# A change to a kernel

A Trainium2 kernel in Tile. Each change is traced through the code before it is run; then its result is given, and at the end why.

## The inputs

From the reference program:

~~~python
D_MODEL = 1024
BATCH = 1
SEQ = 256
DEPTH = 2
GRID_W = 64
CTX_LEN = 256
ATTN_HEADS = 4
ATTN_HEAD_DIM = 64
ATTN_V_DIM = 2 * ATTN_HEAD_DIM
ATTN_WIDTH = ATTN_HEADS * ATTN_V_DIM
QK_WIDTH = ATTN_HEADS * 2 * ATTN_HEAD_DIM
POOL_WINDOWS = (2, 4, 8, 16)
POOL_WIDTH = D_MODEL // 4
POOL_GROUP = POOL_WIDTH // len(POOL_WINDOWS)
CONV_WIDTH = D_MODEL // 4
CONV_KERNEL = 31
CONV_PAD = CONV_KERNEL // 2
MIX_WIDTH = ATTN_WIDTH + POOL_WIDTH + CONV_WIDTH
IN_WIDTH = 2 * QK_WIDTH + ATTN_WIDTH + POOL_WIDTH + 2 * CONV_WIDTH
SPLITS = (QK_WIDTH, 2 * QK_WIDTH, 2 * QK_WIDTH + ATTN_WIDTH,
          2 * QK_WIDTH + ATTN_WIDTH + POOL_WIDTH,
          2 * QK_WIDTH + ATTN_WIDTH + POOL_WIDTH + CONV_WIDTH)
FFN_HIDDEN = ((8 * D_MODEL + 3 * 256 - 1) // (3 * 256)) * 256
ROPE_THETA = 10000.0
EPS = 1e-6
BLOCK_Q = 128
HEAD_DIM = 64
MLA_HEADS = D_MODEL // 2 // HEAD_DIM
MLA_NOPE = 64
MLA_ROPE = 32
MLA_QK = MLA_NOPE + MLA_ROPE
MLA_V = HEAD_DIM
Q_BLOCK = 128
def setup_inputs(seed=0):
    out = dict(first_inputs(seed))
    for name, value in second_inputs(seed + 1).items():
        if name != "x":
            out[name + "_2"] = value
    return out
def setup_inputs(seed=0):
    import zlib
    import numpy as np
    out = dict(_drawn_inputs(seed))
    spreads = {}
    factors = {'norm1_g': 6.968,
     'q_norm_g': 8.0,
     'k_norm_g': 8.0,
     'lambda_q1': 4.4,
     'lambda_k1': 7.047,
     'subln_g': 7.154,
     'pool_scale': 8.0,
     'conv_dw_b': 8.0,
     'conv_ln_g': 8.0,
     'conv_ln_b': 8.0,
     'norm2_g': 5.604,
     'attn_norm_2': 6.51,
     'g_cq_2': 8.0,
     'g_ckv_2': 8.0,
     'g_mla_q_2': 8.0,
     'g_mla_k_2': 8.0,
     'g_dil_q_2': 8.0,
     'g_dil_k_2': 8.0,
     'ffn_norm_2': 2.938,
     'conv_b_2': 6.028,
     'lambda_q2': 8.0}
    for name, (base, spread) in spreads.items():
        noise = np.random.default_rng([zlib.crc32(name.encode()), seed]).standard_normal(out[name].shape)
        drawn = base * np.exp(spread * noise) if base else spread * noise
        out[name] = __import__('jax').numpy.asarray(drawn.astype(out[name].dtype))
    for name, factor in factors.items():
        out[name] = (out[name] * factor).astype(out[name].dtype)
    return out
~~~

## The kernel

This version passes the check below. Parts that the changes do not touch are left out, as marked.

~~~python
import math
from contextlib import ExitStack, nullcontext
import numpy as np
import concourse.bass as bass
import concourse.tile as tile
from concourse import mybir
F32 = mybir.dt.float32
F32R = mybir.dt.float32r
BF16 = mybir.dt.bfloat16
I32 = mybir.dt.int32
AF = mybir.ActivationFunctionType
ALU = mybir.AluOpType
AX = mybir.AxisListType
PSUM = mybir.MemoryType.PSUM if hasattr(mybir, "MemoryType") else bass.MemoryType.PSUM
DRAM = bass.MemoryType.DRAM
P = 128
D = 1024
KD = D // P
SEQ = 256
DEPTH = 2
GRID_W = 64
H1, HD = 4, 64
FF = 2816
NF = FF // P
EPS = 1e-6
CONV_K = 31
CPAD = CONV_K // 2
MH, MQK, MNOPE, MROPE = 8, 96, 64, 32
QL, KVL = 384, 256
DH = 8
THETA = 10000.0
MAGIC = float(0x5F3759DF)
RND = float(1.5 * 2 ** 23)
NEG = -1.0e30
LAG = 2
TAPS = 1.4
C_ID, C_COS, C_SIN, C_INVF, C_SELC, C_SELB, NCONST = 0, 128, 256, 384, 400, 402, 402 + 256
def _bucket(rel):
    nb, n = 16, np.abs(rel)
    max_exact = nb // 2
    large = max_exact + (
        np.log(np.maximum(n, 1).astype(np.float32) / np.float32(max_exact)) / np.float32(math.log(1024 / max_exact))
        * np.float32(nb - max_exact)
    ).astype(np.int32)
    large = np.minimum(large, nb - 1)
    return (rel > 0).astype(np.int32) * nb + np.where(n < max_exact, n, large)
def _constants():
    k = np.zeros((P, NCONST), np.float32)
    k[:, C_ID:C_ID + P] = np.eye(P, dtype=np.float32)
    t = np.arange(SEQ)
    half = HD // 2
    inv = np.float32(THETA) ** (-np.arange(0, half, 2, dtype=np.float32) / np.float32(half))
    ang = np.concatenate(
        [(t // GRID_W).astype(np.float32)[:, None] * inv, (t % GRID_W).astype(np.float32)[:, None] * inv], axis=-1)
    cos, sin = np.cos(ang).astype(np.float32), np.sin(ang).astype(np.float32)
    ci = np.repeat(cos, 2, axis=1)
    si = np.stack([-sin, sin], axis=-1).reshape(SEQ, HD)
    for tt in range(2):
        k[:, C_COS + tt * HD:C_COS + (tt + 1) * HD] = ci[tt * P:(tt + 1) * P]
        k[:, C_SIN + tt * HD:C_SIN + (tt + 1) * HD] = si[tt * P:(tt + 1) * P]
    mh = MROPE // 2
    k[:, C_INVF:C_INVF + mh] = np.float32(THETA) ** (-np.arange(mh, dtype=np.float32) / np.float32(mh))
    for s in range(2):
        for r in (s, s + 2):
            k[r, C_SELC + s] = 1.0
            k[r, C_SELB + s * P:C_SELB + (s + 1) * P] = 1.0
    band = np.zeros((SEQ, 4, SEQ), np.float32)
    for g, w in enumerate((2, 4, 8, 16)):
# ... lines 69 to 77 left out
    one[32] = np.where(cnt > 0, np.log(np.maximum(cnt, 1)), NEG)
    return {"k_main": k, "k_band": band.reshape(2, P, 4 * SEQ), "k_one": one}
class _Space:
    pass
class _Kernel:
    def __init__(self, ctx, tc, io, out):
        self.tc, self.nc, self.io, self.out = tc, tc.nc, io, out
# ... lines 85 to 87 left out
        pool = lambda name, bufs, **kw: ctx.enter_context(tc.tile_pool(name=name, bufs=bufs, **kw))
# ... lines 89 to 104 left out
    def nm(self, s):
        self.n += 1
        return f"{s}{self.n}"
    def A8(self, shape, dt=F32):
        return self.big.tile(shape, dt, tag="A8", name=self.nm("a8_"))
    def S4(self, shape, dt=F32):
        return self.s4.tile(shape, dt, tag="S4", name=self.nm("s4_"))
    def S2(self, shape, dt=F32):
        return self.s2.tile(shape, dt, tag="S2", name=self.nm("s2_"))
    def sm(self, n, dt=F32):
        assert n <= 32
        t = self.small.tile([P, 32], dt, tag="sm", name=self.nm("sm_"))
        return t[:, :n]
    def bank(self, pool="aux"):
        return getattr(self, pool).tile([P, 512], F32, tag=pool, name=self.nm(f"{pool}_"))
    def dma(self, dst, src):
        last = self.last
        with self.tc.issue_after(last) if last is not None else nullcontext():
            i = self.nc.sync.dma_start(dst, src)
        self.last = getattr(i, "ins", i)
    def mm(self, o, lhsT, rhs, start=True, stop=True):
        self.nc.tensor.matmul(o, lhsT, rhs, start=start, stop=stop)
    def rstd(self, ss, n, inv_d):
        g = self.nc.gpsimd
        v, y = self.sm(n), self.sm(n)
        g.tensor_scalar(v, ss, float(inv_d), EPS, op0=ALU.mult, op1=ALU.add)
        g.tensor_tensor(y, v, self.mhalf[:, :n], op=ALU.pow)
        return y
    def rstd8(self, ss, n, inv_d, extra=1.0):
        v_ = self.nc.vector
        v, y, a = self.sm(n), self.sm(n), self.sm(n)
        v_.tensor_scalar(v, ss, float(inv_d), EPS, op0=ALU.mult, op1=ALU.add)
        v_.tensor_scalar(y.bitcast(I32), v.bitcast(I32), -0.5, MAGIC, op0=ALU.mult, op1=ALU.add)
        for it in range(3):
            v_.scalar_tensor_tensor(a, y, -0.5, y, op0=ALU.mult, op1=ALU.mult)
            v_.tensor_mul(a, a, v)
            v_.scalar_tensor_tensor(y, a, 1.5, y, op0=ALU.add, op1=ALU.mult)
        if extra != 1.0:
            v_.tensor_scalar(y, y, float(extra), None, op0=ALU.mult)
        return y
    def pop(self, n=1):
        for _ in range(min(n, len(self.later))):
            self.later.pop(0)()
    def flush(self):
        self.pop(len(self.later))
    def load(self, view, a, b):
        n = a * b
        raw = self.wraw.tile([P, 1024], F32, tag="raw", name=self.nm("raw_"))
        self.dma(raw[:, :n].rearrange("p (a b) -> p a b", a=a), view)
        return raw
    def piece(self, view, a, b):
        nc = self.nc
        n = a * b
        raw = self.load(view, a, b)
        hl = self.whl.tile([P, 2, 1024], F32R, tag="hl", name=self.nm("hl_"))
        nc.scalar.copy(hl[:, 0, :n], raw[:, :n])
        nc.vector.tensor_sub(hl[:, 1, :n], raw[:, :n], hl[:, 0, :n].bitcast(F32))
        hi = hl[:, 0, :n].rearrange("p (a b) -> p a b", a=a)
        lo = hl[:, 1, :n].rearrange("p (a b) -> p a b", a=a)
        return hi, lo
    def wview(self, w, k0, nk, c0, c1):
        return w[k0 * P:(k0 + nk) * P, c0:c1].rearrange("(k p) c -> p k c", p=P)
    def dense(self, stat, nk, w, c0, c1, toks, evac, splits=None, kpp=None, early=False):
        n = c1 - c0
        splits = splits or [(0, n)]
        kpp = kpp or max(1, 1024 // n)
        banks = {(t, j): self.bank("acc") for t in toks for j in range(len(splits))}
        for k0 in range(0, nk, kpp):
            kn = min(kpp, nk - k0)
            hi, lo = self.piece(self.wview(w, k0, kn, c0, c1), kn, n)
            for t in toks:
                for kk in range(kn):
                    k = k0 + kk
                    for j, (s0, s1) in enumerate(splits):
                        o = banks[t, j][:, :s1 - s0]
                        self.mm(o, stat(0, k, t), hi[:, kk, s0:s1], start=(k == 0), stop=False)
                        self.mm(o, stat(0, k, t), lo[:, kk, s0:s1], start=False, stop=False)
                        self.mm(o, stat(1, k, t), hi[:, kk, s0:s1], start=False, stop=(k == nk - 1))
                if early and k0 == 0:
                    self.flush()
                if k0 + kn == nk:
                    for j, (s0, s1) in enumerate(splits):
                        evac(t, j, banks[t, j][:, :s1 - s0])
            if k0 + kn < nk:
                self.pop(-(-len(self.later) * kpp // (nk - k0 - kn)))
            yield
    def transpose4(self, srcs, rows=P):
        b = self.bank()
        for j, s in enumerate(srcs):
            self.nc.tensor.transpose(b[:rows, j * P:(j + 1) * P], s, self.ident)
        return b[:rows, :len(srcs) * P].rearrange("p (j t) -> p j t", t=P)
    def setup(self):
        nc, io = self.nc, self.io
        km = self.cst.tile([P, NCONST], F32, tag="km", name="km")
        nc.scalar.dma_start(km, io["k_main"])
        rows = self.S2([16, P])
        self.dma(rows[0:8, :], io["c"].rearrange("o (k p) -> (o k) p", p=P))
        self.dma(rows[8:16, :], io["c_ctx"].rearrange("(k p) -> k p", p=P))
        self.ident = km[:, C_ID:C_ID + P]
        self.cosI = km[:, C_COS:C_COS + P].rearrange("p (t d) -> p t d", t=2)
        self.sinS = km[:, C_SIN:C_SIN + P].rearrange("p (t d) -> p t d", t=2)
        self.invf = km[:, C_INVF:C_INVF + 16]
        self.selc = km[0:4, C_SELC:C_SELC + 2]
        self.selb = [km[0:4, C_SELB + s * P:C_SELB + (s + 1) * P] for s in range(2)]
        self.mean_w = self.cst.tile([P, P], F32, tag="mean_w", name="mean_w")
        nc.gpsimd.memset(self.mean_w, 1.0 / 256.0)
        self.mean_c = self.mean_w[:, 0:1]
        self.ones = self.cst.tile([P, P], F32, tag="ones", name="ones")
        nc.gpsimd.memset(self.ones, 1.0)
        self.mhalf = self.cst.tile([P, 32], F32, tag="mhalf", name="mhalf")
        nc.gpsimd.memset(self.mhalf, -0.5)
        b = self.bank()
        nc.tensor.transpose(b[:, :16], rows, self.ident[:16, :16])
        cc, th, si = self.sm(16), self.sm(16), self.sm(16)
        nc.vector.tensor_copy(cc, b[:, :16])
        nc.scalar.activation(th, cc, AF.Tanh, scale=0.5)
        nc.vector.tensor_scalar(cc, cc, 0.5, None, op0=ALU.mult)
        nc.vector.scalar_tensor_tensor(si, th, 1.0, cc, op0=ALU.add, op1=ALU.mult)
        self.cs = self.cst.tile([P, KD, 4], F32R, tag="cs", name="cs")
        self.csf = self.cst.tile([P, KD, 2], F32, tag="csf", name="csf")
        v = si.rearrange("p (s k) -> p k s", s=2)
        nc.vector.tensor_copy(self.csf, v)
        nc.vector.tensor_copy(self.cs[:, :, 0:2], v)
        nc.vector.tensor_sub(self.cs[:, :, 2:4], v, self.cs[:, :, 0:2].bitcast(F32))
    def columns(self, items, tag):
        nc = self.nc
        n = max(r + ap.shape[0] for r, ap, _ in items)
        rows = self.setp.tile([n, P], F32, tag=f"rows{tag[:3]}", name=self.nm("rows"))
        if any(ap.shape[1] < P for _, ap, _ in items):
            nc.gpsimd.memset(rows, 0.0)
        for r, ap, c in items:
            self.dma(rows[r:r + ap.shape[0], c:c + ap.shape[1]], ap)
        def turn():
            b = self.bank()
            nc.tensor.transpose(b[:, :n], rows, self.ident[:n, :n])
            cols = self.lay.tile([P, n], F32, tag=tag, name=self.nm(tag))
            nc.vector.tensor_copy(cols, b[:, :n])
            return cols
        return turn
    def ada_bias(self, l, part, dst):
        self.dma(dst, self.io["b_mod"][l:l + 1, part * D:(part + 1) * D].partition_broadcast(P))
    def ada_rows_native(self, l, part):
        banks = [self.bank("acc") for _ in range(2)]
# ... lines 248 to 275 left out
    def ada_sums(self, l, part, streams):
        accs = {s: self.S4([P, D]) for s in streams}
        for k in range(KD):
            raw = self.load(self.wview(self.io["w_mod"][l], k, 1, part * D, (part + 1) * D), 1, D)
            for s in streams:
                c = self.csf[:, k, s:s + 1]
                if k == 0:
                    self.nc.vector.tensor_scalar(accs[s], raw, c, None, op0=ALU.mult)
                else:
                    self.nc.vector.scalar_tensor_tensor(accs[s], raw, c, accs[s], op0=ALU.mult, op1=ALU.add)
            yield
        self._accs = accs
    def rows_to_cols(self, dst, bcol):
        rows, sel = self._rows
        for n in range(2):
            b = self.bank()
            for j in range(4):
                self.mm(b[:, 2 * j:2 * j + 2], rows[n][:, j * P:(j + 1) * P], sel)
            self.nc.vector.tensor_tensor(
                dst[:, 4 * n:4 * n + 4, :], b[:, 0:8].rearrange("p (k s) -> p k s", s=2),
                bcol[:, 4 * n:4 * n + 4].unsqueeze(2).to_broadcast([P, 4, 2]), op=ALU.add)
    def sums_to_cols(self, dst, bcol):
        for s, acc in self._accs.items():
            b = self.bank()
            for j in range(KD):
                self.mm(b[:, j:j + 1], acc[:, j * P:(j + 1) * P], self.ones[:, 0:1])
            self.nc.vector.tensor_add(dst[:, :, s], b[:, 0:KD], bcol)
    def rows_to_gates(self, gates):
        rows, _ = self._rows
        for n in range(2):
            for s, g in enumerate(gates):
                b = self.bank()
                self.mm(b, self.selb[s], rows[n])
                self.nc.vector.tensor_add(g[:, n * 512:(n + 1) * 512], g[:, n * 512:(n + 1) * 512], b)
    def sums_to_gates(self, gates):
        for s, acc in self._accs.items():
            for n in range(2):
                b = self.bank()
                self.mm(b, self.ones, acc[:, n * 512:(n + 1) * 512])
                self.nc.vector.tensor_add(
                    gates[s][:, n * 512:(n + 1) * 512], gates[s][:, n * 512:(n + 1) * 512], b)
    def gate(self, l, part, slot):
        g = self.gatep.tile([P, D], F32, tag=f"gate{slot}", name=self.nm("gate"), bufs=1)
        self.ada_bias(l, part, g)
        return g
    def half_square(self, x, h, ss):
        junk = self.junkp.tile([P, 512], BF16, tag="junk", name=self.nm("jk"))
        self.nc.scalar.activation(
            junk, x[:, h * 512:(h + 1) * 512], AF.Square, scale=D ** -0.5, accum_out=ss[:, h:h + 1])
    def mean_square(self, x):
        ss = self.sm(2)
        for h in range(2):
            self.half_square(x, h, ss)
        return self.halves_rstd(ss)
    def halves_rstd(self, ss, y=None):
        g, v, y = self.nc.gpsimd, self.sm(1), self.sm(1) if y is None else y
        g.tensor_scalar(v, ss[:, 0:1], ss[:, 1:2], EPS, op0=ALU.add, op1=ALU.add)
        g.tensor_tensor(y, v, self.mhalf[:, :1], op=ALU.pow)
        return y
    def parts(self, T):
        if T > 256:
            return [self.A8([P, 4, T], F32R) for _ in range(2)]
        t = self.A8([P, 2, 4, T], F32R)
        return [t[:, 0], t[:, 1]]
    def norm_out(self, T):
        if T <= 256:
            ts = [self.A8([P, 2, 4, T], F32R) for _ in range(2)]
            return [[t[:, 0], t[:, 1]] for t in ts]
        return [[self.A8([P, 4, T], F32R) for _ in range(2)] for _ in range(2)]
    def norm_front(self, x):
        xs, r = self.S4([P, D]), self.mean_square(x)
        for h in range(2):
            cs = slice(h * 512, (h + 1) * 512)
            self.nc.vector.tensor_scalar(xs[:, cs], x[:, cs], r, None, op0=ALU.mult)
        return xs
    def norm_back(self, x, t, G, S, out, halves=(0, 1)):
        nc = self.nc
        i = t * P
        for h in halves:
# ... lines 355 to 362 left out
            else:
# ... lines 364 to 372 left out
                nc.vector.tensor_sub(lo, tmp, hi.bitcast(F32))
    def norm_T(self, res, toks, G, S, out, scaled=True):
        for t in toks:
            self.norm_back(self.norm_front(res(t)) if scaled else res(t), t, G, S, out)
    def norm_step(self, res, G, S, out):
        def done(t):
            xs = self.norm_front(res(t))
            self.later.append(lambda: self.norm_back(xs, t, G, S, out))
        return done
# ... lines 382 to 390 left out
        def products(dst, h, hi, lo, c0, c1):
            for j in range(2):
                o = dst[j][:, c0:c1]
                for kk in range(4):
                    wh, wl = hi[:, kk, j * P:(j + 1) * P], lo[:, kk, j * P:(j + 1) * P]
                    self.mm(o, wh, hT[0][h][:, kk, c0:c1], start=(h == 0 and kk == 0), stop=False)
                    self.mm(o, wh, hT[1][h][:, kk, c0:c1], start=False, stop=False)
                    self.mm(o, wl, hT[0][h][:, kk, c0:c1], start=False, stop=(h == 1 and kk == 3))
# ... lines 399 to 415 left out
    def glu(self, T):
        nc = self.nc
        def act(f, g, u, hi, lo):
            th = self.S2([P, T])
            nc.scalar.activation(th, g, AF.Tanh, scale=0.5)
            nc.vector.scalar_tensor_tensor(th, th, 1.0, g, op0=ALU.add, op1=ALU.mult)
            nc.vector.scalar_tensor_tensor(th, th, 0.5, u, op0=ALU.mult, op1=ALU.mult)
            nc.scalar.copy(hi, th)
            nc.vector.tensor_sub(lo, th, hi.bitcast(F32))
        return act
# ... lines 426 to 506 left out
    def setup1(self, l):
        nc, io = self.nc, self.io
        lam_init = 0.8 - 0.6 * math.exp(-0.3 * l)
        rows = lambda ap: ap.rearrange("(k p) -> k p", p=P)
        it, r, at = [], 0, {}
        for name, ap in (
            ("n1", rows(io["norm1_g"][l])), ("n2", rows(io["norm2_g"][l])), ("ps", rows(io["pool_scale"][l])),
            ("db", rows(io["conv_dw_b"][l])), ("lg", rows(io["conv_ln_g"][l])), ("lb", rows(io["conv_ln_b"][l])),
            ("dw", io["conv_dw_w"][l].rearrange("t (c p) -> (t c) p", p=P)), ("sg", io["subln_g"][l:l + 1, :]),
        ):
            it.append((r, ap, 0))
            at[name] = r
            r += ap.shape[0]
        for name in ("q_norm_g", "k_norm_g"):
            at[name] = r
            it.append((r, io[name][l:l + 1, :], 0))
            it.append((r, io[name][l:l + 1, :], HD))
            r += 1
        tcols = self.columns(it, f"c1_{l}")
        tbcol = self.columns([(0, rows(io["b_mod"][l]), 0)], f"cb_{l}")
        lay = lambda shape, tag: self.lay.tile(
            shape, F32, tag=tag if len(shape) == 4 and shape[1] == 2 or tag == "poolw" else f"{tag}{l}", name=f"{tag}{l}")
        gb = self.setp.tile([P, 6, HD], F32, tag="gb", name=self.nm("gb"))
        pw = lay([P, 2, P], "poolw")
        nc.gpsimd.memset(pw, 0.0)
        for j, name in enumerate(("q_norm_g", "k_norm_g", "lambda_q1", "lambda_q2", "lambda_k1", "lambda_k2")):
            self.dma(gb[:, j, :], io[name][l:l + 1, :].partition_broadcast(P))
        for g in range(4):
            o = (g % 2) * HD
            self.dma(pw[o:o + HD, g // 2, o:o + HD], io["pool_w"][l, g])
        S = _Space()
        def rest():
            cols, bcol = tcols(), tbcol()
            sg = lay([P, 1], "sg")
            nc.vector.tensor_scalar(sg, cols[:, at["sg"]:at["sg"] + 1], 1.0 - lam_init, None, op0=ALU.mult)
            ropeA, ropeB = lay([P, 2, 2, HD], "ropeA"), lay([P, 2, 2, HD], "ropeB")
            for j in range(2):
                for tt in range(2):
                    nc.vector.tensor_mul(ropeA[:, j, tt, :], self.cosI[:, tt, :], gb[:, j, :])
                    sv = self.sinS[:, tt, :].rearrange("p (i e) -> p i e", e=2)
                    gv = gb[:, j, :].rearrange("p (i e) -> p i e", e=2)
                    ov = ropeB[:, j, tt, :].rearrange("p (i e) -> p i e", e=2)
                    for e in range(2):
                        nc.vector.tensor_mul(ov[:, :, e], sv[:, :, e], gv[:, :, 1 - e])
            nc.vector.tensor_mul(gb[:, 2:4, :], gb[:, 2:4, :], gb[:, 4:6, :])
            lsum, lexp = self.sm(2), self.sm(2)
            nc.vector.tensor_reduce(lsum, gb[:, 2:4, :], AX.X, ALU.add)
            nc.scalar.activation(lexp, lsum, AF.Exp)
            nlam = lay([P, 1], "nlam")
            nc.vector.tensor_sub(nlam, lexp[:, 1:2], lexp[:, 0:1])
            nc.vector.tensor_scalar(nlam, nlam, -lam_init, None, op0=ALU.add)
            S.cols, S.bcol, S.sg, S.ropeA, S.ropeB, S.nlam = cols, bcol, sg, ropeA, ropeB, nlam
            S.col = lambda name, j=0: cols[:, at[name] + j:at[name] + j + 1]
            S.part = lambda p: bcol[:, p * KD:(p + 1) * KD]
        S.at, S.pw, S.rest = at, pw, rest
        S.mod = lay([P, 4, KD, 2], "mod")
        return S
    def modulation(self, S, l, which, gname):
        lay = lambda tag: self.lay.tile([P, 2, KD], F32, tag=f"{tag}{l}{which}", name=f"{tag}{l}{which}")
        G, Sv = lay("G"), lay("S")
        for s in range(2):
            self.nc.vector.scalar_tensor_tensor(
                G[:, s, :], S.mod[:, 2 * which + 1, :, s], 1.0, S.cols[:, S.at[gname]:S.at[gname] + KD],
                op0=ALU.add, op1=ALU.mult)
            self.nc.vector.tensor_copy(Sv[:, s, :], S.mod[:, 2 * which, :, s])
        return (lambda t: G[:, t // 2, :]), (lambda t: Sv[:, t // 2, :])
    def start(self):
        nc, io = self.nc, self.io
        rows = lambda ap: ap.rearrange("(k p) -> k p", p=P)
        cols = self.columns([(0, rows(io["norm1_g"][0]), 0), (KD, rows(io["b_mod"][0, 0:2 * D]), 0)], "c0_0")()
        nc.vector.tensor_scalar(cols[:, 2 * KD:], cols[:, 2 * KD:], 1.0, None, op0=ALU.add)
        res = [self.A8([P, 2, D]) for _ in range(2)]
        for t in range(4):
            nc.scalar.dma_start(res[t // 2][:, t % 2, :], io[("x", "ctx")[t // 2]][0, t % 2 * P:(t % 2 + 1) * P, :])
        xT = [self.A8([P, 4, 512]) for _ in range(2)]
        hT = self.norm_out(512)
        G = self.lay.tile([P, 2, KD], F32, tag="G00", name="G00")
        Sv = self.lay.tile([P, 2, KD], F32, tag="S00", name="S00")
        ps = self.bank("ob")
        banks = [[self.bank("acc") for _ in range(2)] for _ in range(2)]
        wm = io["w_mod"][0]
        def mod(c):
            rb, r = self.bank(), self.S2([4, 512])
            for half in range(2):
                hi, lo = self.piece(self.wview(wm, 4 * half, 4, D + c * 256, D + (c + 1) * 256), 4, 256)
                for kk in range(4):
                    k = 4 * half + kk
                    self.mm(rb[0:4, 0:256], self.cs[:, k, 0:4], hi[:, kk, :], start=(k == 0), stop=False)
                    self.mm(rb[0:2, 0:256], self.cs[:, k, 0:2], lo[:, kk, :], start=False, stop=(k == KD - 1))
            nc.scalar.copy(r[0:4, 0:256], rb[0:4, 0:256])
            for half in range(2):
                raw = self.load(self.wview(wm, 4 * half, 4, c * 256, (c + 1) * 256), 4, 256)
                raw = raw.rearrange("p (a b) -> p a b", a=4)
                for kk in range(4):
                    k = 4 * half + kk
                    self.mm(rb[0:2, 256:512], self.csf[:, k, :], raw[:, kk, :], start=(k == 0), stop=(k == KD - 1))
            nc.scalar.copy(r[0:2, 256:512], rb[0:2, 256:512])
            for j in range(2):
                k = 2 * c + j
                o = ps[:, 4 * k:4 * k + 4]
                self.mm(o[:, 0:2], r[0:4, j * P:(j + 1) * P], self.selc)
                nc.tensor.transpose(o[:, 2:4], r[0:2, 256 + j * P:256 + (j + 1) * P], self.ident[:2, :2])
                nc.vector.scalar_tensor_tensor(
                    G[:, :, k], o[:, 0:2], cols[:, 2 * KD + k:2 * KD + k + 1],
                    cols[:, k:k + 1].to_broadcast([P, 2]), op0=ALU.add, op1=ALU.mult)
                nc.vector.tensor_scalar(Sv[:, :, k], o[:, 2:4], cols[:, KD + k:KD + k + 1], None, op0=ALU.add)
        def turn():
            for t in range(4):
                x = res[t // 2][:, t % 2, :]
                nc.vector.tensor_scalar(x, x, self.mean_square(x), None, op0=ALU.mult)
                for h in range(2):
                    b = self.transpose4([x[:, (4 * h + j) * P:(4 * h + j + 1) * P] for j in range(4)])
                    dst = xT[h][:, :, t * P:(t + 1) * P]
                    if h == 0:
                        nc.vector.tensor_copy(dst, b)
                    else:
                        nc.scalar.copy(dst, b)
        def products(c):
            hi, lo = self.piece(self.wview(io["w_in"][0], 2 * c, 2, 1792, 2304), 2, 512)
            for j in range(2):
                k = 2 * c + j
                h, kk = k // 4, k % 4
                for s in range(2):
                    v = xT[h][:, kk, s * SEQ:(s + 1) * SEQ]
                    nc.vector.tensor_scalar(v, v, G[:, s, k:k + 1], Sv[:, s, k:k + 1], op0=ALU.mult, op1=ALU.add)
                nc.scalar.copy(hT[0][h][:, kk, :], xT[h][:, kk, :])
                nc.vector.tensor_sub(hT[1][h][:, kk, :], xT[h][:, kk, :], hT[0][h][:, kk, :].bitcast(F32))
                for ab in range(2):
                    for ct in range(2):
                        o, w = banks[ab][ct], slice(ab * 256 + ct * P, ab * 256 + (ct + 1) * P)
                        self.mm(o, hi[:, j, w], hT[0][h][:, kk, :], start=(k == 0), stop=False)
                        self.mm(o, hi[:, j, w], hT[1][h][:, kk, :], start=False, stop=False)
                        self.mm(o, lo[:, j, w], hT[0][h][:, kk, :], start=False, stop=(k == KD - 1))
        mod(0)
        turn()
        mod(1)
        products(0)
        S = self.setup1(0)
        mod(2)
        products(1)
        mod(3)
        products(2)
        products(3)
        S.rest()
        self.conv_room(2)
        for ct in range(2):
            self.conv_gate(ct, banks[0][ct], banks[1][ct], 512, 2)
        return S, hT
    def qk_chunk(self, S, which, stat, w_in, toks, dstT, rq, gname):
        nc = self.nc
        nt = len(toks)
        s = self.A8([P, nt, 512]) if nt > 2 else self.S4([P, nt, 512])
        ssq = self.sm(32)
        def evac(t, j, b):
            nc.scalar.copy(s[:, t, :], b)
            sq = self.S2([P, 512])
            nc.scalar.activation(sq, b, AF.Square)
            nc.vector.tensor_reduce(ssq[:, t * 8:(t + 1) * 8], sq.rearrange("p (g d) -> p g d", d=HD), AX.X, ALU.add)
        def rope(t):
            sv = s[:, t, :].rearrange("p (g d) -> p g d", d=HD)
            tmp = self.S2([P, 8, HD])
            s4 = sv.rearrange("p g (i e) -> p g i e", e=2)
            t4 = tmp.rearrange("p g (i e) -> p g i e", e=2)
            B4 = S.ropeB[:, which, t, :].rearrange("p (i e) -> p i e", e=2)
            for e in range(2):
                nc.vector.tensor_mul(
                    t4[:, :, :, e], s4[:, :, :, 1 - e], B4[:, :, e].unsqueeze(1).to_broadcast([P, 8, 32]))
            nc.vector.tensor_mul(sv, sv, S.ropeA[:, which, t, :].unsqueeze(1).to_broadcast([P, 8, HD]))
            nc.vector.tensor_add(sv, sv, tmp)
        def finish(t):
            if t < 2:
                rope(t)
            if which == 1:
                sv = s[:, t, :].rearrange("p (g d) -> p g d", d=HD)
                nc.vector.tensor_mul(
                    sv, sv, self.rk[:, t * 8:(t + 1) * 8].unsqueeze(2).to_broadcast([P, 8, HD]))
        def turn(t):
            b2 = self.transpose4([s[:, t, j * P:(j + 1) * P] for j in range(4)])
            d = dstT[:, :, t * P:(t + 1) * P]
            if t < 2:
                nc.scalar.copy(d, b2)
            else:
                nc.scalar.activation(d, b2, AF.Identity, scale=S.col(gname))
# ... lines 690 to 703 left out
        def mms(o, t, k, hi, lo, start, stop):
            self.mm(o, mstat(0, k, t), hi, start=start, stop=False)
            self.mm(o, mstat(0, k, t), lo, start=False, stop=False)
            self.mm(o, mstat(1, k, t), hi, start=False, stop=stop)
# ... lines 708 to 748 left out
    def layer1(self, l, S, xin, hT):
        nc, io = self.nc, self.io
# ... lines 751 to 753 left out
        TQ = len(q_toks) * P
# ... lines 755 to 765 left out
        for kt in range(2):
            self.dma(band[:, kt], io["k_band"][kt].rearrange("p (g t) -> p g t", g=4))
        qT = self.A8([P, H1, TQ])
        kT = self.A8([P, H1, 512])
        rq = self.lay.tile([P, 4, 8], F32, tag=f"rq{l}", name=f"rq{l}")
        def main():
            yield from self.qk_chunk(S, 0, stat, w_in, q_toks, qT, rq, "q_norm_g")
            yield from self.qk_chunk(S, 1, stat, w_in, kv_toks, kT, rq, "k_norm_g")
            yield from self.pool_mix(S, stat, w_in, q_toks, band, mB)
            v.append(self.A8([P, 4, 512]))
            yield from self.dense(
                stat, KD, w_in, 1024, 1536, kv_toks, lambda t, j, b: nc.scalar.copy(v[0][:, t, :], b))
# ... lines 778 to 782 left out
        mstat = lambda hl, k, t: (mA if k < 4 else mB)[hl][:, k % 4, t * P:(t + 1) * P]
        res = {}
        def add(gts):
            def evac(t, n, b):
                cs = slice(n * 512, (n + 1) * 512)
                tmp = self.S2([P, 512])
                nc.vector.tensor_mul(tmp, b, gts[t // 2][:, cs])
                r = res[t // 2][:, t % 2, cs]
                nc.vector.tensor_add(r, r, tmp)
            return evac
        hT2 = None
        if not last:
            gates = [self.gate(l, 2, s) for s in streams]
            def side():
                yield from self.ada_rows_parts(l, 2)
                self.rows_to_gates(gates)
                for p, d in ((3, 2), (4, 3)):
                    yield from self.ada_rows_parts(l, p)
                    self.rows_to_cols(S.mod[:, d], S.part(p))
            rf = lambda t: res[t // 2][:, t % 2, :]
            out = self.out_proj(mstat, io["w_out"][l], TQ, add(gates), lambda t: done(t))
            def side_all():
                yield from side()
                for _ in range(2):
                    next(out)
                    yield
            self.weave(self.diff_attention(S, qT, kT, v, rq, q_toks, mA, LAG), side_all(), 26 / 17)
            for s, name in enumerate(("x", "ctx")):
                res[s] = self.reload(name)
            G2, S2 = self.modulation(S, l, 1, "n2")
            hT2 = self.norm_out(512)
# ... lines 814 to 835 left out
            def done_ffn(t):
                if t == 0:
                    end["hT"] = self.norm_out(512)
                    end["step"] = self.norm_step(rf, *self.modulation(nxt[0], l + 1, 0, "n1"), end["hT"])
                end["step"](t)
            self.weave(
                self.ffn_wide(hT2, io["w_ffn_in"][l], io["w_ffn_out"][l], self.glu(512), add(g2), done_ffn),
                side2(), 0.85)
            return nxt[0], res[0], end["hT"]
        res[0] = xin
        nc.gpsimd.memset(S.mod[:, 2:4, :, 1], 0.0)
        G2, S2 = self.modulation(S, l, 1, "n2")
# ... lines 848 to 856 left out
        def side3():
            yield from self.ada_sums(l, 5, [0])
            self.sums_to_gates(g2)
            bias.extend(self.dil_bias())
            nxt.append(self.prepare2(0))
            yield
            yield
            nxt[0].rest()
# ... lines 865 to 869 left out
    def reload(self, name):
        r = self.A8([P, 2, D])
        for tt in range(2):
            self.dma(r[:, tt, :], self.io[name][0, tt * P:(tt + 1) * P, :])
        return r
    def weave(self, main, side, rate):
        due = 0.0
        for _ in main:
            due += rate
            while due >= 1.0:
                due -= 1.0
                next(side, None)
        for _ in side:
            pass
# ... lines 884 to 888 left out
            def average(gp):
                pb = self.bank()
                for g in range(2):
                    for kt in range(2):
                        self.mm(pb[:, g * 256:(g + 1) * 256], u[:, kt, gp * P:(gp + 1) * P],
                                band[:, kt, 2 * gp + g, :], start=(kt == 0), stop=(kt == 1))
                nc.scalar.copy(pT[0:64, gp, :], pb[0:64, 0:256])
                nc.scalar.copy(pT[64:128, gp, :], pb[64:128, 256:512])
            def mix(gp):
                yb = self.bank()
                self.mm(yb[:, 0:256], S.pw[:, gp, :], pT[:, gp, :])
                hi, lo = (mB[q][:, gp, s * 256:(s + 1) * 256] for q in range(2))
                nc.scalar.activation(hi, yb[:, 0:256], AF.Identity, scale=S.col("ps", gp))
                nc.vector.scalar_tensor_tensor(
                    lo, yb[:, 0:256], S.col("ps", gp), hi.bitcast(F32), op0=ALU.mult, op1=ALU.subtract)
# ... lines 904 to 924 left out
    def conv_room(self, ns):
        nc = self.nc
        self.up = up = self.conv.tile([P, 2, ns, SEQ + 2 * CPAD], F32, tag="up", name=self.nm("up"))
        nc.gpsimd.memset(up[:, :, :, 0:CPAD], 0.0)
        nc.gpsimd.memset(up[:, :, :, CPAD + SEQ:], 0.0)
    def conv_gate(self, ct, a, b, T, ns):
        th = self.S2([P, T])
        self.nc.scalar.activation(th, b[:, :T], AF.Tanh, scale=0.5)
        self.nc.vector.scalar_tensor_tensor(
            self.up[:, ct, :, CPAD:CPAD + SEQ], th.rearrange("p (s t) -> p s t", s=ns), 1.0,
            a[:, :T].rearrange("p (s t) -> p s t", s=ns), op0=ALU.add, op1=ALU.mult)
# ... lines 936 to 997 left out
    def diff_attention(self, S, qT, kT, v, rq, toks, mA, lag):
# ... lines 999 to 1001 left out
        def front(h, t):
# ... lines 1003 to 1009 left out
            for c in range(2):
                sb = self.bank()
                rows = slice(c * HD, (c + 1) * HD)
                self.mm(sb[:, :nk * P], qT[rows, h, t * P:(t + 1) * P], kT[rows, h, k0:k0 + nk * P])
                r = rq[:, t, 2 * h + c:2 * h + c + 1]
                nc.vector.tensor_reduce(mx[:, c:c + 1], sb[:, :nk * P], AX.X, ALU.max)
# ... lines 1016 to 1022 left out
        def back(h, t, p):
            kt = keys(t)
            if h == 0:
                obank[t] = self.bank("ob")
            tb = self.transpose4([p[:, 0, j * P:(j + 1) * P] for j in range(len(kt))])
            aT = self.S2([P, len(kt), P])
            nc.scalar.copy(aT, tb)
            for j in range(len(kt)):
                self.mm(obank[t][:, h * P:(h + 1) * P], aT[:, j, :], v[:, kt[j], h * P:(h + 1) * P],
                        start=(j == 0), stop=(j == len(kt) - 1))
            if h == H1 - 1:
                norm(t)
# ... lines 1035 to 1044 left out
            def turn():
                tb = self.transpose4([on[:, i, :] for i in range(H1)])
                hi, lo = (mA[q][:, :, t * P:(t + 1) * P] for q in range(2))
                nc.scalar.activation(hi, tb, AF.Identity, scale=S.sg)
                nc.vector.scalar_tensor_tensor(lo, tb, S.sg, hi.bitcast(F32), op0=ALU.mult, op1=ALU.subtract)
# ... lines 1050 to 1062 left out
    def setup2(self):
        nc, io = self.nc, self.io
        pr = self.small.tile([2, P], I32, tag="posr", name="posr", bufs=1)
        self.dma(pr, io["positions_2"].rearrange("o (t p) -> (o t) p", p=P))
        rb = self.small.tile([33, 8], F32, tag="relb", name="relb", bufs=1)
        self.dma(rb[0:32, :], io["rel_bias_2"])
        two = self.S4([33, 2, 511])
        oh, bv = two[:, 0, :], two[0:8, 1, :]
        self.dma(oh, io["k_one"])
        yield
        yield
        prf = self.small.tile([2, P], F32, tag="posf", name="posf", bufs=1)
# ... lines 1075 to 1094 left out
        nc.vector.tensor_scalar(ang, ang, lim, -lim, op0=ALU.min, op1=ALU.max)
        half = self.sm(1)
        nc.vector.memset(half, math.pi / 2)
        self.mcos = self.lay.tile([P, 2, 16], F32, tag="mcos", name="mcos")
        self.msin = self.lay.tile([P, 2, 16], F32, tag="msin", name="msin")
        a3 = ang.rearrange("p (t i) -> p t i", t=2)
        nc.scalar.activation(self.msin, a3, AF.Sin)
        nc.vector.scalar_tensor_tensor(ang, ang, -1.0, ang, op0=ALU.mult, op1=ALU.max)
        nc.scalar.activation(self.mcos, a3, AF.Sin, scale=-1.0, bias=half)
        nc.vector.memset(rb[32:33, :], 1.0)
        b = self.bank()
# ... lines 1106 to 1109 left out
        dr = self.dram.tile([8, P, 511], F32, tag="dbias", name="dbias")
        nc.scalar.dma_start(dr, bv.unsqueeze(1).to_broadcast([8, P, 511]))
        self.dr = dr
    def dil_bias(self):
        out = []
        a = self.dr[:, :, :]
        for qt in range(2):
            t = self.A8([P, DH, SEQ])
            src = bass.AP(tensor=a.tensor, offset=a.offset + 255 - qt * P, ap=[[510, P], [P * 511, DH], [1, SEQ]])
            self.dma(t, src)
            out.append(t)
        return out
    def prepare2(self, l):
        nc, io = self.nc, self.io
        rows = lambda ap: ap.rearrange("(k p) -> k p", p=P)
        at, it, r = {}, [], 0
        for name, ap in (
            ("an", rows(io["attn_norm_2"][l])), ("fn", rows(io["ffn_norm_2"][l])), ("cq", rows(io["g_cq_2"][l])),
            ("ckv", rows(io["g_ckv_2"][l])), ("cb", rows(io["conv_b_2"][l])), ("w0", rows(io["conv_w_2"][l, 0])),
            ("mq", io["g_mla_q_2"][l:l + 1, 0:MNOPE]), ("mk", io["g_mla_k_2"][l:l + 1, 0:MNOPE]),
        ):
# ... lines 1131 to 1133 left out
        for name in ("g_dil_q_2", "g_dil_k_2"):
            at[name] = r
            it += [(r, io[name][l:l + 1, :], 0), (r, io[name][l:l + 1, :], HD)]
            r += 1
        ta = self.columns(it, f"c2a_{l}")
        tb = self.columns([(0, rows(io["conv_w_2"][l, 1]), 0), (44, rows(io["conv_w_2"][l, 2]), 0)], f"c2b_{l}")
        gb = self.setp.tile([P, 2, MROPE], F32, tag="gb2", name=self.nm("gb"))
        for j, name in enumerate(("g_mla_q_2", "g_mla_k_2")):
            self.dma(gb[:, j, :], io[name][l:l + 1, MNOPE:MQK].partition_broadcast(P))
        S = _Space()
        def rest():
            ca, cb = ta(), tb()
            lay = lambda shape, tag: self.lay.tile(shape, F32, tag=f"{tag}{l}", name=f"{tag}{l}")
            S.cols = lambda name, n: ca[:, at[name]:at[name] + n]
            S.col = lambda name, j=0: ca[:, at[name] + j:at[name] + j + 1]
            S.wc = lambda t, f: (
# ... lines 1150 to 1166 left out
    def norm2(self, xres, space, end):
        ss = {}
        def done(t, n):
            if not end:
                end["hT"], end["rs"] = self.norm_out(SEQ), {}
            gain = space().cols("an", KD)
            x = xres[:, t, :]
            if n == 0:
                ss[t] = self.sm(2)
            self.half_square(x, n, ss[t])
            if n == 1:
                name = self.nm("rs")
                end["rs"][t] = self.halves_rstd(ss[t], self.lay.tile([P, 1], F32, tag=name, name=name))
            self.later.append(lambda: self.norm_back(x, t, lambda t: gain, None, end["hT"], (n,)))
        return done
    def layer2(self, l, S, xres, bias, begin):
        nc, io = self.nc, self.io
# ... lines 1184 to 1187 left out
        lay = lambda shape, tag: self.lay.tile(shape, F32, tag=f"{tag}{l}", name=f"{tag}{l}")
        def rope(x, which, t, heads):
            tmp = self.S2([P, heads, MROPE])
            for e in range(2):
                sl, so = slice(e * 16, (e + 1) * 16), slice((1 - e) * 16, (2 - e) * 16)
                nc.vector.tensor_mul(
                    tmp[:, :, sl], x[:, :, so], rB[:, which, t, sl].unsqueeze(1).to_broadcast([P, heads, 16]))
            nc.vector.tensor_mul(x, x, rA[:, which, t, :].unsqueeze(1).to_broadcast([P, heads, MROPE]))
            nc.vector.tensor_add(x, x, tmp)
        res = lambda t: xres[:, t, :]
        stat = lambda hl, k, t: hT[hl][k // 4][:, k % 4, t * P:(t + 1) * P]
        w_in = io["w_in_2"][l]
# ... lines 1200 to 1203 left out
        def square(b, t, n, out):
            jk = self.junkp.tile([P, 512], BF16, tag="junk", name=self.nm("jk"))
            nc.scalar.activation(jk[:, :n], b, AF.Square, scale=rs[t], accum_out=out)
        latT = [self.A8([P, 5, SEQ], F32R) for _ in range(2)]
        def turn_latent(t, q, j0, j1, g):
            for j in range(j0, j1):
                v = lat[t][:, j * P:(j + 1) * P]
                nc.vector.tensor_scalar(v, v, rl[t][q], None, op0=ALU.mult)
            b = self.transpose4([lat[t][:, j * P:(j + 1) * P] for j in range(j0, j1)])
            for j in range(j0, j1):
                hi, lo = (latT[x][:, j, t * P:(t + 1) * P] for x in range(2))
                gc = col(g, j - j0)
                nc.scalar.activation(hi, b[:, j - j0, :], AF.Identity, scale=gc)
                nc.vector.scalar_tensor_tensor(
                    lo, b[:, j - j0, :], gc, hi.bitcast(F32), op0=ALU.mult, op1=ALU.subtract)
        rl = {t: {} for t in toks}
        def ev_cq(t, j, b):
            nc.scalar.activation(lat[t][:, 0:QL], b, AF.Identity, scale=rs[t])
            square(b, t, QL, ms[t][:, 0:1])
            rl[t][0] = self.rstd(ms[t][:, 0:1], 1, 1.0 / QL)
            self.later.append(lambda: turn_latent(t, 0, 0, 3, "cq"))
        def ev_ckv(t, j, b):
            nc.scalar.activation(lat[t][:, QL:], b, AF.Identity, scale=rs[t])
            square(b[:, 0:KVL], t, KVL, ms[t][:, 1:2])
            square(b[:, KVL:], t, MROPE, skr[t])
            rl[t][1] = self.rstd(ms[t][:, 1:2], 1, 1.0 / KVL)
            self.later.append(lambda: turn_latent(t, 1, 3, 5, "ckv"))
            rope(lat[t][:, QL + KVL:].unsqueeze(1), 1, t, 1)
# ... lines 1232 to 1247 left out
                def turn():
                    b2 = self.transpose4([s[:, j * P:(j + 1) * P] for j in range(4)])
                    d = dstT[:, :, t * P:(t + 1) * P]
                    if which == 0:
                        nc.scalar.copy(d, b2)
                    else:
                        nc.scalar.activation(d, b2, AF.Identity, scale=dgain)
# ... lines 1255 to 1262 left out
        def ev_q(t, j, b):
# ... lines 1264 to 1275 left out
            def turn(g):
                b2 = self.transpose4([qs[t][:, 4 * g + i, :] for i in range(4)], rows=MQK)
                nc.scalar.copy(qT[0:MQK, 4 * g:4 * g + 4, t * P:(t + 1) * P], b2)
            for g in range(2):
                self.later.append(lambda g=g: turn(g))
        def ev_kv(t, j, b):
# ... lines 1282 to 1302 left out
            def turn(g):
                b2 = self.transpose4([ks[t][:, 4 * g + i, :] for i in range(4)], rows=MQK)
                nc.scalar.activation(
                    kT[0:MQK, 4 * g:4 * g + 4, t * P:(t + 1) * P], b2, AF.Identity, scale=kgain[0:MQK])
            for g in range(2):
                self.later.append(lambda g=g: turn(g))
        def drain(g):
            for _ in g:
                pass
        drain(self.dense(stat, KD, w_in, 0, QL, toks, ev_cq, kpp=2))
        drain(self.dense(stat, KD, w_in, QL, base, toks, ev_ckv, kpp=2))
# ... lines 1314 to 1369 left out
                def turn():
                    tb = self.transpose4([on[:, j * P:(j + 1) * P] for j in range(4)])
                    hi, lo = (mix[q][:, 4 * vi:4 * vi + 4, t * P:(t + 1) * P] for q in range(2))
                    nc.scalar.copy(hi, tb)
                    nc.vector.tensor_sub(lo, tb, hi.bitcast(F32))
                    turned.append(t)
# ... lines 1376 to 1388 left out
        def main():
            yield from attention(
                lambda h, t: qT[0:MQK, h, t * P:(t + 1) * P], lambda h: kT[0:MQK, h, :], mrq, None, 0)
            yield from attention(
                lambda h, t: dqT[sl(h), h // 2, t * P:(t + 1) * P], lambda h: dkT[sl(h), h // 2, :], drq,
                lambda h, t: bias[t][:, h, :], 1)
        def ev_add(t, n, b):
            cs = slice(n * 512, (n + 1) * 512)
            nc.vector.tensor_add(res(t)[:, cs], res(t)[:, cs], b)
        out = self.out_proj(lambda hl, k, t: mix[hl][:, k, t * P:(t + 1) * P],
                            io["w_out_2"][l], SEQ, ev_add, lambda t: done(t), first=0)
        def side():
            yield from dil_chunk(1, base + 512, dkT)
            self.flush()
            yield from self.dense(
                stat, KD, w_in, base + 1024, base + 1536, toks,
                lambda t, j, b: nc.scalar.activation(vv[:, 1, t, :], b, AF.Identity, scale=rs[t]))
            while len(turned) < 2:
                yield
            for _ in range(4):
                next(out)
                yield
                yield
        self.weave(main(), side(), 1.2)
        hT2 = self.norm_out(SEQ)
        done = self.norm_step(res, lambda t: S.cols("fn", KD), None, hT2)
        drain(out)
        self.flush()
        nxt, end = [], {}
        def side2():
            if not last:
                yield
                yield
                nxt.append(self.prepare2(l + 1))
                yield
                yield
                nxt[0].rest()
# ... lines 1426 to 1429 left out
    def run(self):
        self.setup()
        S, hT = self.start()
        S, x, hT = self.layer1(0, S, None, hT)
        self.store = lambda t, n: self.nc.sync.dma_start(
            self.out[0, t * P:(t + 1) * P, n * 512:(n + 1) * 512], x[:, t, n * 512:(n + 1) * 512])
        S, bias, begin = self.layer1(1, S, x, hT)
        for l in range(DEPTH):
            S, begin = self.layer2(l, S, x, bias, begin)
_INS = [
    "x", "c", "ctx", "c_ctx", "w_mod", "b_mod", "norm1_g", "w_in", "q_norm_g", "k_norm_g", "lambda_q1", "lambda_k1",
    "lambda_q2", "lambda_k2", "subln_g", "pool_w", "pool_scale", "conv_dw_w", "conv_dw_b", "conv_ln_g", "conv_ln_b",
    "w_out", "norm2_g", "w_ffn_in", "w_ffn_out", "positions_2", "rel_bias_2", "attn_norm_2", "w_in_2", "g_cq_2",
# ... lines 1443 to 1445 left out
def kernel(**inputs):
# ... lines 1447 to 1449 left out
    arrays, io = {}, {}
# ... lines 1451 to 1454 left out
    for full, a in arrays.items():
        io[full[3:-5]] = nc.dram_tensor(full, a.shape, mybir.dt.from_np(a.dtype), kind="ExternalInput").ap()
    out = nc.dram_tensor("out_0_dram", (1, SEQ, D), F32, kind="ExternalOutput").ap()
    with tile.TileContext(nc) as tc:
        with ExitStack() as ctx:
            _Kernel(ctx, tc, io, out).run()
    r = run_bass_kernel_spmd(nc, [arrays], core_ids=[0])
    return r.results[0]["out_0_dram"]
~~~

## The check

Each version is built for the chip and then run in the instruction-level simulator with its race detector on. The run must end, and the outputs must be finite and agree with the reference within bounds. A version can fail by a data race, a semaphore race, a deadlock, NaN or inf, wrong values, a read of memory that it has not written, or a refusal by the build. The simulator fills memory that was never written with NaN and refuses most reads of bytes that still belong to an earlier tile. Tile gives a tile its slot at its first write; tiles of one tag take their slots in the order in which the code first writes them, while other ready work may be reordered; a deadlock over slots is found when the kernel is built. The race detector takes semaphore waits and drains, with what follows from them, as order. Queue order serves between TensorE's matmuls and transposes, except in the row-tile case below; on another engine it does not order a compute instruction's write after an earlier compute instruction's read, whatever the distance. It also counts as data races, when nothing orders them, two engines on one PSUM bank and 32-partition quadrant, reads included; two matmuls from different row tiles of one tiling mode into one bank and quadrant; and two Pool instructions in which different Q7 cores both read or both write the same 16 partitions, the cores being counted from each operand's start partition. A wait on an engine's compute instruction covers its earlier compute instructions. Most reads of SBUF or PSUM bytes last written under another tensor's name are refused, padding included.

## Change 1, to the kernel above

~~~diff
--- before.py
+++ after.py
@@ -196,10 +196,11 @@
     def setup(self):
         nc, io = self.nc, self.io
         km = self.cst.tile([P, NCONST], F32, tag="km", name="km")
-        nc.scalar.dma_start(km, io["k_main"])
+        nc.scalar.dma_start(km[:, C_ID:C_ID + P], io["k_main"][:, C_ID:C_ID + P])
         rows = self.S2([16, P])
         self.dma(rows[0:8, :], io["c"].rearrange("o (k p) -> (o k) p", p=P))
         self.dma(rows[8:16, :], io["c_ctx"].rearrange("(k p) -> k p", p=P))
+        self.late = lambda: nc.scalar.dma_start(km[:, C_ID + P:], io["k_main"][:, C_ID + P:])
         self.ident = km[:, C_ID:C_ID + P]
         self.cosI = km[:, C_COS:C_COS + P].rearrange("p (t d) -> p t d", t=2)
         self.sinS = km[:, C_SIN:C_SIN + P].rearrange("p (t d) -> p t d", t=2)
@@ -573,11 +574,9 @@
     def start(self):
         nc, io = self.nc, self.io
         rows = lambda ap: ap.rearrange("(k p) -> k p", p=P)
-        cols = self.columns([(0, rows(io["norm1_g"][0]), 0), (KD, rows(io["b_mod"][0, 0:2 * D]), 0)], "c0_0")()
-        nc.vector.tensor_scalar(cols[:, 2 * KD:], cols[:, 2 * KD:], 1.0, None, op0=ALU.add)
         res = [self.A8([P, 2, D]) for _ in range(2)]
-        for t in range(4):
-            nc.scalar.dma_start(res[t // 2][:, t % 2, :], io[("x", "ctx")[t // 2]][0, t % 2 * P:(t % 2 + 1) * P, :])
+        def xload(t):
+            self.dma(res[t // 2][:, t % 2, :], io[("x", "ctx")[t // 2]][0, t % 2 * P:(t % 2 + 1) * P, :])
         xT = [self.A8([P, 4, 512]) for _ in range(2)]
         hT = self.norm_out(512)
         G = self.lay.tile([P, 2, KD], F32, tag="G00", name="G00")
@@ -586,6 +585,7 @@
         banks = [[self.bank("acc") for _ in range(2)] for _ in range(2)]
         wm = io["w_mod"][0]
         def mod(c):
+            nonlocal cols
             rb, r = self.bank(), self.S2([4, 512])
             for half in range(2):
                 hi, lo = self.piece(self.wview(wm, 4 * half, 4, D + c * 256, D + (c + 1) * 256), 4, 256)
@@ -594,13 +594,22 @@
                     self.mm(rb[0:4, 0:256], self.cs[:, k, 0:4], hi[:, kk, :], start=(k == 0), stop=False)
                     self.mm(rb[0:2, 0:256], self.cs[:, k, 0:2], lo[:, kk, :], start=False, stop=(k == KD - 1))
             nc.scalar.copy(r[0:4, 0:256], rb[0:4, 0:256])
+            if c == 0:
+                xload(0)
+                turns = self.columns([(0, rows(io["norm1_g"][0]), 0), (KD, rows(io["b_mod"][0, 0:2 * D]), 0)], "c0_0")
             for half in range(2):
                 raw = self.load(self.wview(wm, 4 * half, 4, c * 256, (c + 1) * 256), 4, 256)
+                if c == 0:
+                    xload(1 + half)
                 raw = raw.rearrange("p (a b) -> p a b", a=4)
                 for kk in range(4):
                     k = 4 * half + kk
                     self.mm(rb[0:2, 256:512], self.csf[:, k, :], raw[:, kk, :], start=(k == 0), stop=(k == KD - 1))
             nc.scalar.copy(r[0:2, 256:512], rb[0:2, 256:512])
+            if c == 0:
+                xload(3)
+                cols = turns()
+                nc.vector.tensor_scalar(cols[:, 2 * KD:], cols[:, 2 * KD:], 1.0, None, op0=ALU.add)
             for j in range(2):
                 k = 2 * c + j
                 o = ps[:, 4 * k:4 * k + 4]
@@ -637,8 +646,10 @@
                         self.mm(o, hi[:, j, w], hT[0][h][:, kk, :], start=(k == 0), stop=False)
                         self.mm(o, hi[:, j, w], hT[1][h][:, kk, :], start=False, stop=False)
                         self.mm(o, lo[:, j, w], hT[0][h][:, kk, :], start=False, stop=(k == KD - 1))
+        cols = None
         mod(0)
         turn()
+        self.late()
         mod(1)
         products(0)
         S = self.setup1(0)
~~~

### Trace

1. Hunks in order.
 - Hunk 1, `setup`: the one load of `km` ([128, 658] F32, pool `cst`, tag `km`) becomes a load of columns 0:128. A closure `self.late` is stored that would load columns 128:658 on the ScalarE queue.
 - Hunk 2, `start`: the immediate `columns(...)()` call and its `+1.0` leave. The four ScalarE-queue loads of `res` become `xload(t)`, which goes through `self.dma` on the sync queue.
 - Hunk 3, `mod`: gains `nonlocal cols`.
 - Hunk 4, `mod`, for c == 0 only: `xload(0)`, then `columns` (tag `rowsc0_` in `setp`), then `xload(1)` and `xload(2)` in the second half loop, then `xload(3)`, `turns()` and the `+1.0`.
 - Hunk 5: `cols = None` before `mod(0)`, and `self.late()` after `turn()` and before `mod(1)`.

2. Hunk 1, the bytes. The constants are C_ID=0, C_COS=128, C_SIN=256, C_INVF=384, C_SELC=400, C_SELB=402, NCONST=658. The early DMA writes 0:128. The late DMA writes 128:658. Together they cover the 658 columns with no overlap. The views map as follows: `ident` to 0:128, `cosI` to 128:256, `sinS` to 256:384, `invf` to 384:400, `selc` to `km[0:4, 400:402]`, `selb` to 402:658. Only `ident` lies in the early part. The question is therefore which of the other views is read before `self.late()` is traced.

3. Who calls `late`. In the printed lines `self.late = lambda: ...` only creates the closure and issues nothing. The one call is `self.late()` in `start`, after `mod(0)` and `turn()`. `run` does `self.setup()` and then `self.start()`, so everything in `setup`, `mod(0)` and `turn()` comes ahead of it in program order.

4. Readers in `setup`. `nc.tensor.transpose(b[:, :16], rows, self.ident[:16, :16])` reads km[0:16, 0:16], written by the early DMA. `mean_w`, `ones` and `mhalf` are their own tiles with their own memsets. The `cs` and `csf` chain reads `si`. Nothing there touches column 128 or above, so `setup` is covered.

5. Readers in `mod(0)`, by hand.
 - First half loop: `piece` loads [128, 4, 256], and 4 values of kk give two matmuls each into `rb[0:4, 0:256]` and `rb[0:2, 0:256]`. k=0 starts, k=7 stops. The operands are `cs` and the weights, not `km`.
 - `nc.scalar.copy(r[0:4, 0:256], rb[0:4, 0:256])` writes `r`.
 - Second half loop: `csf` against `raw` into `rb[0:2, 256:512]`, then a copy to `r[0:2, 256:512]`.
 - Then for j=0, k=0 and o=ps[:, 0:4]: `self.mm(o[:, 0:2], r[0:4, j * P:(j + 1) * P], self.selc)`. The moving operand is `self.selc`, that is km[0:4, 400:402].
 - j=1, k=1 and o=ps[:, 4:8] read the same two columns again.

6. Is anything else able to have written km[0:4, 400:402] by then? The early DMA stops at column 128. `km` is a fresh `cst` tile, and the printed `setup` has no memset of it. The late DMA is traced after this matmul. Tile derives its dependencies from accesses in program order, so it treats the late DMA as a write after the read and makes it wait for the matmul. No reordering can therefore bring the constants in first. The matmul reads 2 columns on 4 partitions that nobody has written, on every schedule.

7. What follows from that read. Those bytes hold the NaN fill. The product o[:, 0:2] would be NaN, and `scalar_tensor_tensor(G[:, :, k], o[:, 0:2], ...)` would carry it into G for k=0 and 1. `products(0)` would then carry it into `xT` and `hT`. The NaN is the result, and the unwritten operand is what is met first. For c=1, 2 and 3 `self.selc` is in place, because `self.late()` precedes `mod(1)`. Only c=0 is struck.

8. Do `turn()` or the transposes in `mod(0)` read late columns as well? `self.ident[:2, :2]` is km[0:2, 0:2], and `transpose4` passes `self.ident`. Both lie in 0:128. `mean_square` uses `mhalf`. These are clean.

9. Hunk 4, the name `cols`. `nonlocal cols` needs a binding in `start`, and `cols = None` supplies it even though it stands later in the source. It runs before `mod(0)`. `cols = turns()` runs in `mod(0)` before the j loop reads `cols[:, 2 * KD + k:...]`. The items have 8 + 16 = 24 rows, and `cols[:, 16:24]` gets the `+1.0`, as before. Python order is sound.

10. Is an aux bank held too long? Inside `mod(0)`, `rb` is live until `nc.scalar.copy(r[0:2, 256:512], rb[0:2, 256:512])`. `turns()` takes its `b` after that copy is traced, so no slot cycle arises from the nesting even with few `aux` buffers. The count itself is in the lines left out of `__init__`. The `ob` bank `ps` is first written after `turns()`, in a pool of its own.

11. The moved `res` loads. t=0 goes to res[0][:, 0], t=1 to res[0][:, 1], t=2 and 3 to res[1]. The calls are `xload(0)`, `xload(1 + half)` with half 0 and 1, and `xload(3)`, so each t is loaded once. All are traced before `turn()` multiplies `x` in place. The first writes of A8 tiles stay in the order res[0], res[1], then `xT` and `hT`. `raw` is rearranged only after `xload(1 + half)`, but it is a view of a tile already loaded. `self.dma` adds an order edge to the previous sync DMA, and each trigger points backwards in the trace, so these edges alone close no cycle.

12. Later readers of the late columns. `rest()` uses `cosI` and `sinS` after `setup1(0)`, hence after `self.late()`. `rows_to_gates` uses `selb` in layer 1. Readers of `invf` fall in left-out lines, and none can precede `start`. All of these come after the write.

13. Weighing. The register of names, the banks and the moved loads hold. The deferral of columns 128:658 does not: `mod(0)` uses `self.selc` at columns 400:402 before `self.late()` has been traced, with no other writer. That is certain on every schedule and stands very early in the kernel, ahead of any NaN it would produce. The forecast is a failure as a read of never-written memory. NaN on the way is the second-best description of the same fault.

Verdict before the run: it reads memory that it has not written, or goes out of bounds (chance of passing: 3 in 100).

### Result

The version read memory that it had not written, or went out of bounds.

~~~text
RuntimeError: Attempt to read data for sbuf tensor km_102 (id: 6) accessed memory that's uninitialized
~~~

## Trying a fix

Steps 5 and 6 found it: `km_102` is the tile `km`, and its unwritten bytes are columns 400:402, read as `self.selc`. The message prints no column. The late load must be traced before the j loop of `mod(0)`; its `c == 0` block suffices.

~~~diff
--- before.py
+++ after.py
@@ -609,4 +609,5 @@
             if c == 0:
                 xload(3)
+                self.late()
                 cols = turns()
                 nc.vector.tensor_scalar(cols[:, 2 * KD:], cols[:, 2 * KD:], 1.0, None, op0=ALU.add)
@@ -650,5 +651,4 @@
         mod(0)
         turn()
-        self.late()
         mod(1)
         products(0)
~~~

The load of columns 128:658 is now traced before the first use of `self.selc`, so Tile makes that matmul wait for it. It still runs once, split from the identity and traced behind the first weight loads. It takes no new tile or bank and waits on nothing later. The remaining risk is a second fault hidden until now, in the moved `res` loads or the `aux` slots, whose count is not printed; this is unlikely. Chance of passing: 91 in 100.

The patched version passed the check.

The run confirms that tracing the late load ahead of the selector's first reader passes the check; the patched version was not run on a chip. It cures the fault, but gives up the deferral past `turn()` and past the j loop of `mod(0)`. "The late load must be traced before the j loop" is too strong: columns 400:402 alone need that. Loading them early in `setup` is another place to mend.

## Why change 1 failed

The rule comes from program order: Tile orders the accesses it is given, and a load traced after a read becomes a write after that read, so it cannot supply the data. Before the change, the one load of all 658 columns in `setup` stood ahead of every view's reader.

A chip would be harmed as well, by the code (not run there): the selector would be leftover SBUF bytes, spoiling `G` for k = 0 and 1 and then `products(0)`.

The trace in hindsight. The forecast was right. Steps 5 and 6 decided it, and both hold. The column map of step 2, the 24 rows and the `+1.0` on 16:24 of step 9 and the four `xload` calls of step 11 recount.

Step 12's claim that no reader of `invf` precedes `start` follows from the printed `run` and `setup`: `setup` makes the view and does not read it. Step 10 leaves the `aux` count open. The patched version keeps the moved `res` loads and `nonlocal cols` unchanged and moves the one call of `self.late()` earlier, into `mod(0)`. Its pass bears out steps 9 to 11 for the checker, the open `aux` count included.

To carry over. When one load of a packed constant tile is split and part of it deferred, list every view of the tile with its column range and find each view's first reader in trace order, small selectors included. Each reader ahead of the deferred call must read only columns that a write traced before it covers, here the early range.
